# A change to a kernel

A Trainium2 kernel in raw Bass. Each change is traced through the code before it is run; then its result is given, and at the end why.

## The inputs

From the reference program:

~~~python
D_MODEL = 1024
BATCH = 1
SEQ = 512
DEPTH = 1
CHUNK = 64
D_MLSTM = D_MODEL // 2
D_POOL = D_MODEL - D_MLSTM
N_HEADS = 4
HEAD_DIM = D_MLSTM // N_HEADS
CONV_WIDTH = 4
POOL_WINDOWS = (2, 4, 8, 16)
N_POOL_GROUPS = len(POOL_WINDOWS)
POOL_GROUP_DIM = D_POOL // N_POOL_GROUPS
N_EXPERT_GROUPS = 4
EXPERTS_PER_GROUP = 8
N_EXPERTS = N_EXPERT_GROUPS * EXPERTS_PER_GROUP
TOP_K = 2
D_EXPERT = D_MODEL // 2
MOE_BLOCK = 128
EPS = 1e-6
COL_U = 0
COL_V = COL_U + D_MLSTM
COL_O = COL_V + D_MLSTM
COL_I = COL_O + D_MLSTM
COL_F = COL_I + N_HEADS
COL_P = COL_F + N_HEADS
IN_COLS = COL_P + D_POOL
DEPTH_2 = 2
N_A = DEPTH_2 // 2
N_B = DEPTH_2 - N_A
CHUNK_2 = 128
D_GATE = D_MODEL
N_GROUPS = 8
GROUP_DIM = D_GATE // N_GROUPS
N_HEADS_2 = 8
HEAD_DIM_2 = 64
V_DIM = 2 * HEAD_DIM_2
QK_WIDTH = N_HEADS_2 * 2 * HEAD_DIM_2
V_WIDTH = N_HEADS_2 * V_DIM
Q_BLOCK = 128
D_FF = int(math.ceil(8 * D_MODEL / 3 / 256) * 256)
_drawn_inputs = setup_inputs
def setup_inputs(seed=0):
    out = dict(first_inputs(seed))
    for name, value in second_inputs(seed + 1).items():
        if name != "x":
            out[name + "_2"] = value
    return out
def setup_inputs(seed=0):
    import zlib
    import numpy as np
    out = dict(_drawn_inputs(seed))
    spreads = {}
    factors = {'b_igate': 200.0,
     'b_router_group': 3.08,
     'b_router_expert': 2.745,
     'b_norm_2': 3.422,
     'b_lambda_2': 5.873,
     'b_subln_2': 3.441}
    for name, (base, spread) in spreads.items():
        noise = np.random.default_rng([zlib.crc32(name.encode()), seed]).standard_normal(out[name].shape)
        drawn = base * np.exp(spread * noise) if base else spread * noise
        out[name] = jnp.asarray(drawn.astype(out[name].dtype))
    for name, factor in factors.items():
        out[name] = (out[name] * factor).astype(out[name].dtype)
    return out
~~~

## The kernel

This version passes the check below. Parts that the changes do not touch are left out, as marked.

~~~python
from contextlib import ExitStack
import collections
import math
import concourse.bass as bass
from concourse import mybir
F32 = mybir.dt.float32
F32R = mybir.dt.float32r
BF16 = mybir.dt.bfloat16
I32 = mybir.dt.int32
ALU = mybir.AluOpType
ACT = mybir.ActivationFunctionType
AX = mybir.AxisListType.X
P = 128
D = 1024
T = 512
TB = 4
KC = 8
NE = 32
DE = 512
CAP = 128
NOVF = 8
NBLK = NE + NOVF
# ... lines 23 to 27 left out
HALF = 64
# ... lines 29 to 45 left out
    def up(self):
        self.n += 1
        return self.sem, 1
    def now(self):
        return self.sem, self.n
class Ring:
    def __init__(self, S, banks):
        self.S, self.banks, self.groups, self.counts = S, banks, {}, {}
# ... lines 54 to 56 left out
    def plan(self, name, n, freed="bank_act", full="mm", on=None, start=0):
# ... lines 58 to 70 left out
    def bank(self, name, i=0):
        return self.banks[self.groups[name, i][4]]
# ... lines 73 to 75 left out
    def done(self, name, i=0):
        g = self.groups[name, i]
        return self.S(g[2]), g[3]
    def fill(self, name, i=0):
        return self.S(self.groups[name, i][0]), 1
    def free(self, name, i=0):
        return self.S(self.groups[name, i][2]), 1
    def claim(self, e, name, i=0):
        before = self.groups[name, i][5]
# ... lines 85 to 87 left out
class Stream:
    def __init__(self, S):
        self.S, self.items, self.w, self.ends, self.index = S, [], [], {}, {}
        self.raw, self.hi, self.lo = [], [], []
        self.done_by, self.after, self.since, self.quads, self.sums = [], [], {}, [], None
        self.mids = self.halved = 0
        self.ticks, self.at, self.quad_of = [0], [], {}
        self.raw_places, self.raw_last, self.raw_count, self.raw_of = [0, 1], {}, {4: 1, 5: 1, 6: 1, 7: 1, 8: 1, 9: 1, 12: 12, 13: 12, 10: 2, 11: 2, 14: 2, 15: 2}, []
        self.places, self.place_last, self.place_of, self.gain = [0, 1], {}, [], []
        self.split_more = None
# ... lines 98 to 100 left out
        def freed(z):
            if z not in self.raw_last:
                return -1, -1
            done = self.done_by[self.raw_last[z]]
            return len(self.w) + self.raw_last[z] if done < 0 else done, self.raw_last[z]
        place = min(self.raw_places, key=(lambda z: self.raw_last.get(z, -1)) if self.in_turn else freed)
        n = self.raw_count.get(place, 0)
        self.raw_of.append((place, self.raw_last.get(place, -1), n))
        self.raw_last[place], self.raw_count[place] = i, n + 1
# ... lines 110 to 121 left out
        place = min(self.places, key=self.last_in)
# ... lines 123 to 133 left out
    def add(self, name, ap, a, b, gain=None):
# ... lines 135 to 146 left out
        first, over, low, right = items
# ... lines 148 to 162 left out
        place, _, n = self.raw_of[i]
        return self.landed(place), 16 * (n + 1)
    def landed(self, place):
        return self.S({8: "early8", 9: "early9", 12: "ada_in0", 13: "ada_in1"}.get(place, f"load{place}" if place < 8 else f"early{place - 8}"))
    def freed(self, i):
        if i in self.spent:
            return self.spent[i]
        return self.S("w_lo"), self.ticks[self.done_by[i] + 1]
# ... lines 171 to 183 left out
    def block(self, q, k, halves=True):
        items, a, _ = self.quads[q]
        i, at = items[k]
# ... lines 187 to 219 left out
        before = q - 1 if self.wide(q) or q > 0 and self.wide(q - 1) else q - 2
# ... lines 221 to 231 left out
        i, at = items[0]
# ... lines 233 to 239 left out
        e.dma_start(self.block(q, 0, False)[0], self.total(q, False)[0], accum_op=ALU.add).then_inc(self.S("sum3"), 16)
        e.wait_ge(self.S("negated"), 3 * q + 3)
        e.wait_ge(*self.loaded(items[2][0]))
        e.dma_start(self.block(q, 1, False)[0], self.block(q, 2, False)[0], accum_op=ALU.add).then_inc(self.S("sum4"), 16)
    def load(self, e, upto):
        while self.n_load < min(upto, len(self.items)):
            i = self.n_load
            ap = self.items[i]
            place, before, _ = self.raw_of[i]
            if before >= 0:
                e.wait_ge(*self.freed(before))
            if isinstance(ap, tuple):
                position, part = ap
                if position not in self.chosen:
                    self.chosen[position] = self.choose(e, position)
                ap = part(self.chosen[position])
            if len(ap.shape) == 2:
                e.dma_start(self.raw[place][:, :], ap).then_inc(self.landed(place), 16)
                self.n_load += 1
                continue
            n = ap.shape[1] * ap.shape[2]
            e.dma_start(self.raw[place][:, 0:n].rearrange("p (c n) -> p c n", c=ap.shape[1]), ap).then_inc(
                self.landed(place), 16)
            self.n_load += 1
# ... lines 264 to 282 left out
    def high(self, e, upto):
        while self.n_hi < min(upto, len(self.w)):
            i, a, b = self.w[self.n_hi]
            place, before = self.place_of[self.n_hi]
# ... lines 287 to 311 left out
    def low(self, e, upto, halves=2):
        while self.n_lo < min(upto, len(self.w)):
            j, (i, a, b) = self.n_lo, self.w[self.n_lo]
            n = a * b
            z = self.place_of[j][0]
            hi, lo, gain, raws = self.hi[z], self.lo[z], self.gain[j], self.halves(j)
            for h in range(len(raws)):
                c = slice(h * n // len(raws), (h + 1) * n // len(raws))
                if h < self.halved:
                    continue
                if h == halves:
                    self.halved = 1
                    return
                e.wait_ge(self.S("w_hi"), self.ticks[j] + h + 1)
                if gain is None:
                    e.tensor_tensor(lo[:, c], raws[h], hi[:, c].bitcast(F32), ALU.subtract).then_inc(self.S("w_lo"), 1)
                else:
                    raw = self.raw[self.raw_of[i][0]]
                    for k in range(h * a // 2, (h + 1) * a // 2):
                        c = slice(k * b, (k + 1) * b)
                        m = e.scalar_tensor_tensor(out=lo[:, c], in0=raw[:, c], scalar=gain(k), in1=hi[:, c].bitcast(F32),
                                                   op0=ALU.mult, op1=ALU.subtract)
                    m.then_inc(self.S("w_lo"), 1)
            self.halved = 0
            self.n_lo += 1
# ... lines 337 to 345 left out
def program(nc, g, out):
    ctx = ExitStack()
    with ctx:
        scope = [ctx]
        where = {}
        def sb(name, shape, dt=F32):
            t = scope[-1].enter_context(nc.sbuf_tensor(name, shape, dt))
            where[name] = nc.sbuf_base - math.prod(shape[1:]) * (2 if dt == BF16 else 4)
            return t
        def same(name, other, shape, dt=F32, skip=0):
            return nc.alloc_sbuf_tensor_at(name, shape, dt, offset=where[other] + skip)
# ... lines 357 to 360 left out
        S = Sems(nc, ctx)
        R = Ring(S, [ctx.enter_context(nc.psum_tensor(f"ps{i}", [P, 512], F32)) for i in range(8)])
        W = Stream(S)
        def stt(e, o, x, s, y, o1, o2):
            return e.scalar_tensor_tensor(out=o, in0=x, scalar=s, in1=y, op0=o1, op1=o2)
        def mm(e, o, l, r, start, stop):
            return e.matmul(o, l, r, start=start, stop=stop, skip_group_check=True)
# ... lines 368 to 371 left out
        X = sb("X", [P, TB, D])
        XN = sb("XN", [P, TB, D])
        ident = sb("ident", [P, P])
# ... lines 375 to 377 left out
        tmpT = [sb(f"tmpT{i}", [P, 512]) for i in range(2)]
# ... lines 379 to 392 stand in the diff
            W.hi.append(sb(f"whi{i}", [P, SLOT], F32R))
# ... lines 394 to 476 left out
        for x in ("hi", "lo"):
            for z in range(4):
                W.raw.append(same(f"raw_w{x}{z}", f"w{x}{z}", [P, SLOT]))
        SG.append(sb("SGs", [P, DE // 2]))
# ... lines 481 to 493 stand in the diff
        hT2 = [sb("hT2h", [P, KC, T], F32R), sb("hT2l", [P, KC, T], F32R)]
# ... lines 495 to 501 stand in the diff
        YW = sb("YW", [P, D])
        YB = [YW[:, :], tmpT[1][:, :]]
# ... lines 504 to 509 left out
        W.sums = same("sums", "tmpT0", [P, 2 * D])[:, :]
# ... lines 511 to 530 left out
        EARLY.append(same("early4", "whi1", [P, SLOT])[:, :])
        PART5 = [EG[:, 0:D], acc[1][:, :], acc[0][:, :]] + [EARLY[3 + k // 2][:, k % 2 * D:k % 2 * D + D] for k in range(5)]
        AS = [W.raw[2][:, 0:D], W.raw[2][:, D:2 * D]]
# ... lines 534 to 539 stand in the diff
# ... lines 540 to 550 left out
# ... lines 551 to 557 stand in the diff
            return 0 if big(n) else 1
        def alike(n):
            return n - 4 if big(n) else n - 2 if big(n - 1) else n - 1
        def expert_piece(n, weight, q):
            def rows(w):
# ... lines 563 to 572 left out
        weights = {"eg": "w_expert_gate", "eu": "w_expert_up", "ed": "w_expert_down"}
# ... lines 574 to 579 left out
        used = [x for n in range(NE) for x in in_order_of_use(n)] + [("ed", NE - 1, 0), ("ed", NE - 1, 1)]
        used[4:8] = used[6:8] + used[4:6]
# ... lines 582 to 588 stand in the diff
                expert_items(n, short)
        W.raw_places, W.in_turn = [0, 1, 2, 3], False
# ... lines 591 to 629 left out
        W.places = [0, 1, 2, 3]
# ... lines 631 to 633 left out
        W.places = [0, 1, 2]
# ... lines 635 to 643 left out
        def t_plan(name, freed, item=None):
# ... lines 645 to 652 left out
        A_, V_ = "bank_act", "bank_vec"
# ... lines 654 to 676 left out
        for kc, bank in ((5, 7), (6, 2), (7, 3)):
# ... lines 678 to 727 left out
        def pieces_plan(short, n, name, banks, freed):
            R.plan(name, banks, freed)
            W.mid_whole(W.plain[f"{short}{n}"][0])
            W.spent[W.plain[f"{short}{n}"][1]] = R.full(name, banks - 1)
        for n in range(NE + 1):
            if n > 0:
                R.plan(f"et{n - 1}", 1, V_)
# ... lines 735 to 741 stand in the diff
                pieces_plan("eu", n, f"eu{n}", 1, V_)
        for j in W.index["gv"]:
# ... lines 744 to 783 left out
        freed = [R.groups["tf3", kc][4] for kc in range(KC)]
# ... lines 785 to 815 left out
        for tb, z in enumerate((rest, rest, keys, keys)):
            R.plan(f"ao0.{tb}", 1, V_, on=z)
        for tb, z in enumerate((keys, rest, rest, keys)):
# ... lines 819 to 824 left out
        R.turn = collections.deque(sorted(R.turn, key=lambda z: (z == late, z in turned or z in sums)))
# ... lines 826 to 828 left out
        row = 0
# ... lines 830 to 891 left out
        def idle_pe(e, b, n, a=4):
            for _ in range(n):
                mm(e, b[:, 0:a * P].rearrange("p (a n) -> p a n", a=a), ident[:, :], ident[:, :].unsqueeze(1).broadcast_to([P, a, P]),
                   True, True)
# ... lines 896 to 1206 left out
                e.tensor_tensor(GF[:, hs], GF[:, hs], R.bank("ada5", h)[:, :], ALU.add).then_inc(*R.free("ada5", h))
# ... lines 1208 to 1259 left out
        def mix_out_pe(e, kcs, tbs, between=None):
# ... lines 1261 to 1414 left out
        def rows_wo_pe(e, tb, between=None):
# ... lines 1416 to 1435 left out
        def logits_pe(e, tb, kcs=range(KC)):
# ... lines 1437 to 1615 left out
        def first_vec(e, own):
            e.memset(onesf[:, :], 1.0).then_inc(S("c_vec"), 1)
            e.memset(epst[:, 0:1], EPS).then_inc(S("c_vec"), 1)
            e.memset(epst[:, 1:2], -0.5).then_inc(S("c_vec"), 1)
            e.memset(oneb[:, :], 1.0).then_inc(S("c_vec"), 1)
            for a in AR:
# ... lines 1622 to 1628 stand in the diff
# ... lines 1629 to 1787 left out
                e.tensor_tensor(UC[h], UC[h], SO[h], ALU.mult).then_inc(S("hh"), 1)
# ... lines 1789 to 2014 left out
            e.tensor_tensor(small[:, 36:40], small[:, 32:36], sx(7), ALU.mult).then_inc(S("gates"), 1)
# ... lines 2016 to 2028 left out
            e.tensor_copy(CT[:, :], CV[:, :]).then_inc(S("table"), 1)
        def first_pool(e, own):
# ... lines 2031 to 2043 left out
            e.affine_select(out=sv, in_=sv, compare_op=ALU.not_equal, fill=1.0, base=0,
                            pattern=[[1, 4], [0, P]], channel_multiplier=-1).then_inc(S("c_pool"), 1)
# ... lines 2046 to 2048 left out
            e.affine_select(out=tri[:, :], in_=tri[:, :], compare_op=ALU.is_gt, fill=0.0, base=0,
                            pattern=[[1, P]], channel_multiplier=-1).then_inc(S("c_pool"), 1)
# ... lines 2051 to 2112 left out
        def fetch(e, n):
# ... lines 2114 to 2116 left out
            e.indirect_dma_start(out=XN[0:h, n % 4, :], out_offset=None, in_=xn_d,
                                 in_offset=bass.IndirectOffsetOnAxis(ap=TOK[0:h, n:n + 1], axis=0),
                                 bounds_check=T - 1, oob_is_err=False).then_inc(S(f"rows{n % 4}"), 16)
        def spread(e, n):
            z = n % 2
            if not big(n):
                if n == 1:
                    e.wait_ge(S("gates"), 3)
                e.wait_ge(*R.done(f"ey{n}"))
                e.indirect_dma_start(out=y_d.rearrange("a (b n) -> (a b) n", b=2),
                                     out_offset=bass.IndirectOffsetOnAxis(ap=D2[:, n:n + 1], axis=0),
                                     in_=YB[z][:, 0:512], in_offset=None, bounds_check=4 * T - 1, oob_is_err=False).then_inc(S(f"y_out{z}"), 16)
                return
            e.wait_ge(*R.done(f"ey{n}", 1))
            e.indirect_dma_start(out=y_d, out_offset=bass.IndirectOffsetOnAxis(ap=DST[:, n:n + 1], axis=0),
                                 in_=YB[z], in_offset=None, bounds_check=2 * T - 1, oob_is_err=False).then_inc(S(f"y_out{z}"), 16)
        def experts_pool(e, own):
# ... lines 2134 to 2137 left out
            e.wait_ge(S("gates"), 1)
            e.dma_start(gate_d.rearrange("(p i) o -> p (i o)", p=P), small[:, 32:40]).then_inc(S("gates_out"), 16)
            e.wait_ge(S("y_zero"), 16)
# ... lines 2141 to 2156 stand in the diff
            e.dma_start(BSP[:, :, :].rearrange("p g t -> p (g t)"),
# ... lines 2158 to 2168 stand in the diff
                e.affine_select(out=WSN[q], in_=WSN[q], compare_op=ALU.is_ge, fill=0.0, base=0,
                                pattern=[[0, 4], [-1, P]], channel_multiplier=1).then_inc(S("ws_masked"), 1)
# ... lines 2171 to 2187 stand in the diff
            e.wait_ge(*own.now())
            for k in range(2):
# ... lines 2190 to 2206 stand in the diff
                e.wait_ge(S("ws_masked"), q + 1)
                for k in range(4):
                    i = e.transpose(b[:, k * P:(k + 1) * P], WSN[q][:, k, :], ident[:, :])
                i.then_inc(*R.fill("ws", q))
        def gating_act(e):
            for q in range(2):
                e.wait_ge(*R.full("ws", q))
                e.activation(WS[:, 4 * q:4 * q + 4, :], R.bank("ws", q)[:, :].rearrange("p (c n) -> p c n", c=4),
                             ACT.Copy).then_inc(*R.free("ws", q))
        def every(x, c):
            return x.rearrange("p (r c) -> p c r", c=c)
        def turn_pe(e, n):
            e.wait_ge(S(f"rows{n % 4}"), 16 * (n // 4 + 1))
# ... lines 2220 to 2261 left out
                    i.then_inc(*R.fill(f"{name}{n}"))
# ... lines 2263 to 2269 stand in the diff
                i = e.transpose(b[:, k * P:(k + 1) * P], x[:, k, :], ident[:, :])
            i.then_inc(*R.fill(f"et{n}"))
        def rows_out_pe(e, n):
            by = [R.claim(e, f"ey{n}", 0), R.claim(e, f"ey{n}", 1)]
            e.wait_ge(*R.done(f"et{n}"))
            for q, item in enumerate(W.plain[f"ed{n}"]):
                w = W.raw_part(item, 2)
                e.wait_ge(*W.loaded(item))
                for hh in range(2):
# ... lines 2279 to 2281 left out
                    if q == 1:
                        i.then_inc(*R.fill(f"ey{n}", hh))
                if q == 0:
                    i.then_inc(S("w_used"), 1)
# ... lines 2286 to 2292 stand in the diff
                e.wait_ge(*W.loaded(item))
# ... lines 2294 to 2299 left out
                else:
                    i.then_inc(*R.fill(f"ey{n}"))
# ... lines 2302 to 2313 left out
        AHEAD = W.index["gv"][2]
# ... lines 2315 to 2321 left out
        def half_turn_vec(e, n):
            e.wait_ge(*R.full(f"x{n}"))
# ... lines 2324 to 2336 stand in the diff
                    e.wait_ge(*R.done(f"eu{alike(n)}"))
                else:
                    e.wait_ge(S("table"), 1)
                e.wait_ge(*R.full(f"eg{n}"))
                x = SG[kind(n)]
# ... lines 2342 to 2351 stand in the diff
            ada5_vec(e)
            def gated(n):
                e.wait_ge(*R.full(f"et{n}"))
                if n > 0:
                    e.wait_ge(*R.full(f"ey{alike(n)}", 1))
                e.tensor_copy(GTs[:, :, :], R.bank(f"et{n}")[:, :].rearrange("p (c n) -> p c n", c=4)).then_inc(*R.free(f"et{n}"))
            def half_gated(n):
                e.wait_ge(*R.full(f"et{n}"))
                if n > 1:
                    e.wait_ge(*R.full(f"ey{alike(n)}"))
# ... lines 2362 to 2369 left out
            for n in range(NE):
                if n > 0 and big(n - 1):
# ... lines 2372 to 2389 stand in the diff
            for n in range(NOVF):
                r = e.alloc_register(f"more{n}")
                e.reg_load(r, CT[0:1, NOVF:NOVF + 1])
# ... lines 2393 to 2395 left out
                if n == 0:
# ... lines 2397 to 2403 stand in the diff
            def body(n):
                r = e.alloc_register(f"expert{n}")
                e.reg_load(r, CT[0:1, n:n + 1])
                v = e.snap(r, min_val=0, max_val=NE - 1)
                for i in range(6):
# ... lines 2409 to 2415 left out
                    else:
                        w = g["w_expert_down"][0][bass.ds(v, 1), :, :]
# ... lines 2418 to 2445 stand in the diff
                e.wait_ge(S("more_rows"), 16 * (n + 1))
                for kc in range(KC):
                    i = e.transpose(banks[kc // 4][:, kc % 4 * P:(kc % 4 + 1) * P], XN[:, 0, kc * P:(kc + 1) * P], ident[:, :])
                i.then_inc(S("more_turned"), 1)
# ... lines 2450 to 2463 left out
                for q in range(2):
                    t = 6 * n + 4 + q
                    e.wait_ge(S(f"more_load{t % 2}"), 16 * (t // 2 + 1))
                    for hh in range(2):
                        for k in range(2):
# ... lines 2469 to 2475 stand in the diff
                e.wait_ge(S("more_used"), 6 * n + 4)
                e.activation(SOo[:, :], banks[2][:, :], ACT.Silu).then_inc(S("more_silu"), 1)
            more(e, body)
        def more_vec(e):
            def body(n):
                e.wait_ge(S("more_turned"), n + 1)
                for half in range(2):
                    e.tensor_copy(XO[:, 4 * half:4 * half + 4, :],
                                  banks[half][:, :].rearrange("p (c n) -> p c n", c=4)).then_inc(S("more_x"), 1)
                e.wait_ge(S("more_silu"), n + 1)
                e.tensor_tensor(SOo[:, :], SOo[:, :], banks[3][:, :], ALU.mult).then_inc(S("more_g"), 1)
                e.wait_ge(S("more_gt"), n + 1)
# ... lines 2488 to 2504 stand in the diff
                    rows = slice(HALF * h, HALF * (h + 1))
                    mm(e, bs[h][:, :], HOT[rows, tb * P:(tb + 1) * P], YB[1][rows, :], False, True).then_inc(*R.fill("jn", 2 * tb + h))
        def join_vec(e, own):
            def second(tb):
                e.wait_ge(S("rstd"), 8 + 2 * tb + 1)
                e.tensor_scalar(XN[:, tb, :], XN[:, tb, :], small[:, 8 + tb:9 + tb], None, ALU.mult).then_inc(S("xn"), 1)
# ... lines 2511 to 2536 stand in the diff
            e.wait_ge(S("rstd"), 14)
# ... lines 2538 to 2543 stand in the diff
                stt(e, X[:, tb, :], X[:, tb, :], small[:, 20 + tb:21 + tb], FGa[:, :], ALU.mult, ALU.mult)
        def join_act(e, own):
# ... lines 2546 to 2552 stand in the diff
                e.wait_ge(S("xn"), GAINED[tb])
                square(DUMP[2 * tb % 4 + 1], XN[:, tb, :], 4 + tb, "mean_sq")
            tb = TB - 1
# ... lines 2556 to 2562 stand in the diff
# ... lines 2563 to 2589 left out
        def gmlp_pool(e, own):
            join_pool(e, own)
            gating_pool(e)
            for tb in range(TB):
# ... lines 2594 to 2600 stand in the diff
# ... lines 2601 to 2725 left out
            def up(n, m, p):
                j = up_pieces(l, n)[m]
                w, x = W.parts(j), rows_in(hT, p)
                b = R.claim(e, f"up{l}.{n}.{p}")
                e.wait_ge(*W.lowered(j))
                if n == 1 and p in SUM_ORDER:
                    e.wait_ge(S("left_lo"), 16 + left_before(l) + SUM_ORDER.index(p) + 1)
                for k in range(2):
                    for kc in range(4):
                        i = mm3(e, b[:, k * 256:(k + 1) * 256], [y[:, kc, k * P:(k + 1) * P] for y in w], [y[:, kc, :] for y in x],
                                k == 0 and kc == 0 and p in (1, 5, 2), kc == 3)
                i.then_inc(*R.fill(f"up{l}.{n}.{p}"))
# ... lines 2738 to 2782 left out
            def up(n, m, p):
                at = chunks(n)
                if p == 1:
                    copy(n, p, FA[:, at, EARLY_T])
                if p == 5:
                    if n > 1:
                        e.wait_ge(*gated(l, n - 1, 2))
                    copy(n, p, LATE[1][:, :, :])
                if p == 6:
                    copy(n, p, LATE[0][:, :, :])
                if p == 4:
                    e.wait_ge(*R.done(f"up{l}.{n}.2"))
                    e.activation(FA[:, at, EARLY_T], FA[:, at, EARLY_T], ACT.Silu).then_inc(S("silu"), 1)
                    e.wait_ge(*R.full(f"up{l}.{n}.4"))
                    e.activation(FA[:, at, LATE_T], two(R.bank(f"up{l}.{n}.4")), ACT.Silu).then_inc(*R.free(f"up{l}.{n}.4"))
# ... lines 2798 to 2867 left out
            def low(gi, a, m, lo=0, hi=None):
                k, p = 7 * (gi % 3) + m, ORDER[m]
                cs = slice(lo, a if hi is None else hi)
                e.wait_ge(S("left_hi"), splits(l, gi, m, 0 if hi is not None else 1))
                lo, x, hi = operand(1, k, a)[:, cs, :], left(p, a)[:, cs, :], operand(0, k, a)[:, cs, :].bitcast(F32)
                if p == 5:
                    stt(e, lo, x, -1.0, hi, ALU.mult, ALU.subtract).then_inc(S("left_lo"), 1)
                else:
                    e.tensor_tensor(lo, x, hi, ALU.subtract).then_inc(S("left_lo"), 1)
# ... lines 2877 to 3426 left out
        def attn_vec(e, own):
# ... lines 3428 to 3452 left out
            def scale(h):
# ... lines 3454 to 3458 left out
            def low(h):
                e.wait_ge(S("mx_hi"), h + 1)
                stt(e, MX[1][:, h, :], R.bank(f"an{h}")[:, :], ls[:, 6:7], MX[0][:, h, :].bitcast(F32), ALU.mult,
                    ALU.subtract).then_inc(*R.free(f"an{h}"))
# ... lines 3463 to 3543 left out
        W.choose = choose
        W.n_load = W.n_hi = W.n_lo = 0
        block = ctx.enter_context(nc.Block())
        LAST = 576
        @block.sync
        def _(e):
            first_sync(e)
            e.wait_ge(*R.full("rk"))
            e.wait_ge(S("chosen"), 3)
# ... lines 3553 to 3564 stand in the diff
# ... lines 3565 to 3567 left out
            e.dma_start(GF[:, :], g["final_norm_2"].partition_broadcast(P)).then_inc(S("final_in"), 16)
            e.wait_ge(S("x_last"), TB + 1)
            e.dma_start(out[0, 3 * P:, 0:LAST], X[:, 3, 0:LAST]).then_inc(S("out"), 16)
        @block.tensor
# ... lines 3572 to 3578 stand in the diff
            ffn_pe(e, 1, hT5, 4)
        @block.scalar
# ... lines 3581 to 3666 left out
~~~

## The check

Each version is built for the chip and then run in the instruction-level simulator with its race detector on. The run must end, and the outputs must be finite and agree with the reference within bounds. A version can fail by a data race, a semaphore race, a deadlock, NaN or inf, wrong values, a read of memory that it has not written, or a refusal by the build. The simulator fills memory that was never written with NaN and refuses most reads of bytes that still belong to an earlier tile.

## Change 1, to the kernel above

~~~diff
--- before.py
+++ after.py
@@ -379,14 +379,13 @@
         GF = sb("GF", [P, D])
         small = sb("small", [P, 64])
         LASTG = sb("LASTG", [P, 4])
-        LASTI = sb("LASTI", [P, 4], I32)
         RB = sb("RB", [P, 36])
         WR = sb("WR", [P, KC, 36])
         DST = sb("DST", [P, NBLK], I32)
         CT = sb("CT", [1, NOVF + 1], I32)
         TOK = sb("TOK", [P, NBLK], I32)
         ORD = sb("ORD", [P, 1], I32)
-        LT = sb("LT", [P, 1], I32)
+        LT = sb("LT", [P, 2], I32)
         for i in range(3):
             W.raw.append(sb(f"raw{i}", [P, SLOT]))
         for i in range(2):
@@ -481,13 +480,15 @@
         GM.append(sb("GMs", [P, DE // 2]))
         DD, D2 = (sb(x, [P, NE], I32) for x in ("DD", "D2"))
         DF = sb("DF", [P, NE])
+        GI = [sb(f"GI{i}", [P, NBLK], I32) for i in range(4)]
+        GIF = [sb(f"GIF{i}", [P, NBLK]) for i in range(2)]
         pop()
         push()
         RWt = [sb(f"RW{i}", [P, 4, DE]) for i in range(2)]
         XO = sb("XO", [P, KC, P])
         SOo = sb("SOo", [P, DE])
-        GO = sb("GO", [P, TB, P])
-        YO = sb("YO", [P, D])
+        YO = same("YO", "raw6", [P, D])
+        GO = same("GO", "raw6", [P, TB, P], skip=4096)
         pop()
         push()
         UT = sb("UT", [P, KC, T])
@@ -495,7 +496,8 @@
         WS = sb("WS", [P, 8, P])
         BSP = sb("BSP", [P, 8, P])
         FGa = sb("FGa", [P, D])
-        DG = sb("DG", [P, 2, TB, P])
+        HOTB = sb("HOTB", [P, T])
+        GF2 = sb("GF2", [P, 512])
         Y2 = [[XN[:, 2 * tb + k, :] for k in range(2)] for tb in range(2)]
         Y2.append([same(f"Y2{i}", "raw7", [P, D], skip=4096 * i)[:, :] for i in range(2)])
         Y2.append([same(f"Y2{2 + i}", "raw5", [P, D], skip=4096 * i)[:, :] for i in range(2)])
@@ -534,6 +536,8 @@
         DUMP = [UT[:, 2 * i:2 * i + 2, :].rearrange("p a n -> p (a n)") for i in range(4)]
         HOT = tmpT[0]
         HOTI = same("HOTI", "FGa", [P, T], I32)
+        MOREI = same("MOREI", "XN", [P, T], I32, skip=4096)
+        MOREH, MOREG = XN[:, 2, 0:T], XN[:, 3, 0:2]
         gate_d = nc.dram_tensor("gate_d", [2 * T, 1], F32, kind="Internal").ap()
         xn_d = nc.dram_tensor("xn_d", [T, D], F32, kind="Internal").ap()
         y_d = nc.dram_tensor("y_d", [2 * T, D], F32, kind="Internal").ap()
@@ -551,7 +555,7 @@
         for h in (0, 512):
             for k in (4, 0):
                 n_item("wo", g["w_out"][0], k, 4, h)
-        W.split_more = len(W.w)
+        W.split_more = len(W.w) + 2
         def big(n):
             return n % 4 == 0
         def kind(n):
@@ -582,7 +586,7 @@
         pieces_in(*used[0:2])
         W.raw_places, W.in_turn = [0, 1, 2, 4, 5, 6, 3, 7, 8, 9, 12, 13, 10, 11, 14, 15], True
         pieces_in(*used[2:-8])
-        W.raw_places = [4, 6, 10, 11, 14, 15]
+        W.raw_places, W.raw_kept = [0, 1, 2, 3, 4, 6, 10, 11, 14, 15], dict(W.raw_last)
         pieces_in(*used[-8:])
         for n in range(NE):
             for short in ("eg", "eu", "ed"):
@@ -735,7 +739,7 @@
             if n < NE:
                 pieces_plan("eg", n, f"eg{n}", 1, A_)
             if n > 0:
-                pieces_plan("ed", n - 1, f"ey{n - 1}", 2 if big(n - 1) else 1, A_)
+                pieces_plan("ed", n - 1, f"ey{n - 1}", 2 if big(n - 1) else 1, V_)
             if n + 1 < NE:
                 R.plan(f"x{n + 1}", 2 if big(n + 1) else 1, V_)
             if n < NE:
@@ -1622,7 +1626,7 @@
                 e.memset(a[:, :].bitcast(F32), 0.0).then_inc(S("c_vec"), 1)
             e.memset(PT[:, :, 0:16], 0.0).then_inc(S("c_vec"), 1)
             e.memset(ZR[:, :], 0.0).then_inc(S("c_vec"), 1)
-            e.memset(LASTG[:, 0:1], 0.0).then_inc(S("c_vec"), 1)
+            e.memset(LASTG[:, 0:2], 0.0).then_inc(S("c_vec"), 1)
             e.wait_ge(*R.done("vc"))
             ada_early(e, own, 1)
             e.wait_ge(*R.full("vt"))
@@ -2141,16 +2145,15 @@
             e.wait_ge(S("tokens"), 1)
             for h in (0, HALF):
                 e.dma_start(DD[h:h + HALF, :], DST[0:HALF, 0:NE]).then_inc(S("twice"), 16)
-                e.dma_start(LT[h:h + HALF, :], TOK[0:HALF, NE - 1:NE]).then_inc(S("twice"), 16)
+                e.dma_start(LT[h:h + HALF, :], TOK[0:HALF, NE - 2:NE]).then_inc(S("twice"), 16)
             for n in range(NE):
                 if n + 4 < NE:
                     fetch(e, n + 4)
-                if n < NE - 1:
+                if n < NE - 2:
                     spread(e, n)
-                if n == 8:
-                    gates_pool(e)
                 if n == 12:
                     last_rows_pool(e, own)
+            add_rows_pool(e, own)
         WSN = [z[:, :].rearrange("p (g s) -> p g s", g=4) for z in tmpT]
         def gating_loads_act(e):
             e.wait_ge(*R.full("jn", 2 * TB - 1))
@@ -2158,11 +2161,6 @@
                         g["a_b_sp_2"][0].rearrange("g t -> (g t)").partition_broadcast(P)).then_inc(S("bsp"), 16)
             for q in range(2):
                 e.dma_start(WSN[q], g["a_w_sp_2"][0, 4 * q:4 * q + 4].rearrange("g t s -> t g s")).then_inc(S(f"wsn{q}"), 16)
-        def gates_pool(e):
-            for k in range(2):
-                for tb in range(TB):
-                    e.tensor_scalar(DG[:, k, tb, :], ident[:, :], small[:, 32 + 4 * k + tb:33 + 4 * k + tb], None, ALU.mult).then_inc(
-                        S("weights"), 1)
         def gating_pool(e):
             for q in range(2):
                 e.wait_ge(S(f"wsn{q}"), 16)
@@ -2171,17 +2169,21 @@
         def last_rows_pool(e, own):
             e.wait_ge(S("gates_out"), 16)
             e.wait_ge(S("gates"), 4)
-            e.indirect_dma_start(out=LASTG[:, 0:1], out_offset=None, in_=gate_d,
-                                 in_offset=bass.IndirectOffsetOnAxis(ap=LASTI[:, 2:3], axis=0),
-                                 bounds_check=2 * T - 1, oob_is_err=False).then_inc(S("gates_in"), 16)
+            for i, at in enumerate((NE - 2, NE - 1)):
+                e.indirect_dma_start(out=LASTG[:, i:i + 1], out_offset=None, in_=gate_d,
+                                     in_offset=bass.IndirectOffsetOnAxis(ap=GI[3][:, at:at + 1], axis=0),
+                                     bounds_check=2 * T - 1, oob_is_err=False).then_inc(S("gates_in"), 16)
             e.iota(HOTI[:, :], pattern=[[1, T]], base=0, channel_multiplier=0).then_inc(*own.up())
             e.wait_ge(S("twice"), 64)
-            e.tensor_copy(LASTG[:, 1:2], LT[:, :]).then_inc(*own.up())
+            e.tensor_copy(LASTG[:, 2:4], LT[:, :]).then_inc(*own.up())
             e.wait_ge(*own.now())
             e.tensor_copy(HOT[:, :], HOTI[:, :]).then_inc(*own.up())
-            e.wait_ge(*own.now())
-            e.wait_ge(S("gates_in"), 16)
-            e.tensor_scalar(HOT[:, :], HOT[:, :], LASTG[:, 1:2], LASTG[:, 0:1], ALU.is_equal, ALU.mult).then_inc(S("weights"), 1)
+            e.tensor_copy(HOTB[:, :], HOTI[:, :]).then_inc(*own.up())
+            e.wait_ge(*own.now())
+            e.wait_ge(S("gates_in"), 32)
+            for i, x in enumerate((HOTB, HOT)):
+                e.tensor_scalar(x[:, :], x[:, :], LASTG[:, 2 + i:3 + i], LASTG[:, i:i + 1], ALU.is_equal, ALU.mult).then_inc(
+                    S("weights"), 1)
         def half_rows_vec(e, own):
             e.wait_ge(S("twice"), 64)
             e.tensor_copy(DF[:, :], DD[:, :]).then_inc(*own.up())
@@ -2190,17 +2192,21 @@
                 hs = slice(HALF * k, HALF * (k + 1))
                 e.tensor_scalar(D2[hs, :], DF[hs, :], 2.0, float(k), ALU.mult, ALU.add).then_inc(S("gates"), 1)
         def last_rows_vec(e, own):
-            d, row, block = DD[:, NE - 1:NE], LASTI[:, 0:1], LASTI[:, 1:2]
+            d, row, block, at = (x[:, :] for x in GI)
+            e.tensor_copy(d[:, 0:NE], DD[:, :]).then_inc(*own.up())
+            e.tensor_copy(d[:, NE:NBLK], DST[:, NE:NBLK]).then_inc(*own.up())
+            e.wait_ge(*own.now())
             e.tensor_scalar(row, d, P - 1, None, ALU.bitwise_and).then_inc(*own.up())
             e.wait_ge(*own.now())
             e.tensor_tensor(block, d, row, ALU.subtract).then_inc(*own.up())
             e.wait_ge(*own.now())
-            e.tensor_copy(LASTG[:, 2:4], LASTI[:, 0:2]).then_inc(*own.up())
-            e.wait_ge(*own.now())
-            e.tensor_scalar(LASTG[:, 2:3], LASTG[:, 2:3], 8.0, None, ALU.mult).then_inc(*own.up())
-            e.tensor_scalar(LASTG[:, 3:4], LASTG[:, 3:4], 1.0 / P, None, ALU.mult).then_inc(*own.up())
-            e.wait_ge(*own.now())
-            e.tensor_tensor(LASTI[:, 2:3], LASTG[:, 2:3], LASTG[:, 3:4], ALU.add).then_inc(S("gates"), 1)
+            e.tensor_copy(GIF[0][:, :], row).then_inc(*own.up())
+            e.tensor_copy(GIF[1][:, :], block).then_inc(*own.up())
+            e.wait_ge(*own.now())
+            e.tensor_scalar(GIF[0][:, :], GIF[0][:, :], 8.0, None, ALU.mult).then_inc(*own.up())
+            e.tensor_scalar(GIF[1][:, :], GIF[1][:, :], 1.0 / P, None, ALU.mult).then_inc(*own.up())
+            e.wait_ge(*own.now())
+            e.tensor_tensor(at, GIF[0][:, :], GIF[1][:, :], ALU.add).then_inc(S("gates"), 1)
         def gating_pe(e):
             for q in range(2):
                 b = R.claim(e, "ws", q)
@@ -2263,7 +2269,7 @@
         def turn_gated_pe(e, n):
             b = R.claim(e, f"et{n}")
             if n == NE - 1:
-                idle_pe(e, b, 2)
+                idle_pe(e, b, 1)
             e.wait_ge(*R.done(f"eu{n}"))
             x = every(GM[kind(n)][:, :], 4 if big(n) else 2)
             for k in range(x.shape[1]):
@@ -2286,7 +2292,7 @@
         def half_rows_out_pe(e, n):
             b = R.claim(e, f"ey{n}")
             if n == NE - 1:
-                idle_pe(e, b, 2)
+                idle_pe(e, b, 1)
             e.wait_ge(*R.done(f"et{n}"))
             for q, item in enumerate(W.plain[f"ed{n}"]):
                 w = W.raw_part(item, 2)
@@ -2324,13 +2330,15 @@
             if n >= 2:
                 e.wait_ge(*R.full(f"eu{n - 2}"))
             e.tensor_copy(XS[n % 2][:, :, :], R.bank(f"x{n}")[:, :].rearrange("p (c n) -> p c n", c=KC)).then_inc(*R.free(f"x{n}"))
-        def out_act(e, n):
+        def out_vec(e, n):
             z = n % 2
             if n >= 2:
                 e.wait_ge(S(f"y_out{z}"), 16 * (n // 2))
             for hh in range(2 if big(n) else 1):
+                hs = slice(hh * 512, (hh + 1) * 512)
                 e.wait_ge(*R.full(f"ey{n}", hh))
-                e.activation(YB[z][:, hh * 512:(hh + 1) * 512], R.bank(f"ey{n}", hh)[:, :], ACT.Copy).then_inc(*R.free(f"ey{n}", hh))
+                e.tensor_tensor(YB[z][:, hs], R.bank(f"ey{n}", hh)[:, :], GF[:, hs] if big(n) else GF2[:, :], ALU.mult).then_inc(
+                    *R.free(f"ey{n}", hh))
         def experts_act(e, own):
             def silu(n):
                 if n > 1:
@@ -2342,10 +2350,28 @@
                 e.activation(x[:, :], R.bank(f"eg{n}")[:, 0:x.shape[1]], ACT.Silu).then_inc(*R.free(f"eg{n}"))
             for n in range(NE):
                 silu(n)
-                if n > 0:
-                    out_act(e, n - 1)
-            out_act(e, NE - 1)
+            scale_rows_act(e)
             W.high(e, AHEAD)
+        def rows_added(tb, k):
+            return (S("xa"), 2 * tb + k + 1) if tb < 2 else (S("early4"), 32 + 1 + k)
+        def add_rows_vec(e, *tbs):
+            for k in range(2):
+                for tb in tbs:
+                    if k == 0:
+                        e.wait_ge(S(f"y_in{tb}"), 32)
+                    else:
+                        e.wait_ge(*rows_added(tb, 0))
+                    stt(e, X[:, tb, :], Y2[tb][k], small[:, 32 + 4 * k + tb:33 + 4 * k + tb], X[:, tb, :], ALU.mult, ALU.add).then_inc(
+                        rows_added(tb, k)[0], 1)
+        def scale_rows_act(e):
+            e.wait_ge(S("y_in3"), 32)
+            for k in range(2):
+                e.activation(Y2[3][k], Y2[3][k], ACT.Copy, scale=small[:, 35 + 4 * k:36 + 4 * k]).then_inc(S("early0"), 1)
+        def add_rows_pool(e, own):
+            e.wait_ge(S("early0"), 32 + 2)
+            e.tensor_tensor(Y2[3][0], Y2[3][0], Y2[3][1], ALU.add).then_inc(*own.up())
+            e.wait_ge(*own.now())
+            e.tensor_tensor(X[:, 3, :], X[:, 3, :], Y2[3][0], ALU.add).then_inc(S("early1"), 1)
         def experts_vec(e, own):
             turn_vec(e, 0)
             table_vec(e, own)
@@ -2372,18 +2398,37 @@
                     gated(n - 1)
                 elif n > 0:
                     half_gated(n - 1)
+                if n > 0:
+                    out_vec(e, n - 1)
                 if n + 1 < NE and big(n + 1):
                     turn_vec(e, n + 1)
                 elif n + 1 < NE:
                     half_turn_vec(e, n + 1)
                 product(n)
+                if n == 0:
+                    e.wait_ge(*R.done("ada5", 1))
+                    for h in range(2):
+                        rows = slice(HALF * h, HALF * (h + 1))
+                        e.tensor_copy(GF2[rows, :], GF[rows, h * 512:(h + 1) * 512]).then_inc(*own.up())
+                    e.wait_ge(*own.now())
                 if n == 1:
                     half_rows_vec(e, own)
                 if n == 4:
                     last_rows_vec(e, own)
             half_gated(NE - 1)
-            W.low(e, AHEAD)
+            add_rows_vec(e, 0)
+            out_vec(e, NE - 1)
+            add_rows_vec(e, 1)
         banks = R.banks
+        def more_or_join_pe(e):
+            e.wait_ge(S("table"), 1)
+            r = e.alloc_register("none_more")
+            e.reg_load(r, CT[0:1, 7:8])
+            with e.If_eq(r, NOVF):
+                join_pe(e)
+            with e.Else():
+                more_pe(e)
+                join_pe(e)
         def more(e, body):
             e.wait_ge(S("table"), 1)
             open_ = []
@@ -2397,7 +2442,7 @@
                     e.wait_ge(*R.done(f"ey{NE - 1}"))
                     e.wait_ge(*R.done(f"et{NE - 1}"))
                 body(n)
-                e.wait_ge(S("more_y"), 16 * (n + 1))
+                e.wait_ge(S("xa"), 4 + 8 * (n + 1))
             for x in reversed(open_):
                 x.__exit__(None, None, None)
         def more_sync(e):
@@ -2418,28 +2463,31 @@
                         w = w.rearrange("a (c p) n -> p (a c) n", p=P)[:, 2 * (i - 4):2 * (i - 4) + 2, :]
                         dst = RWt[t % 2][:, :, :].rearrange("p (a b) n -> p a (b n)", a=2)
                     e.dma_start(dst, w).then_inc(S(f"more_load{t % 2}"), 16)
-                e.wait_ge(S("more_y"), 16 * (n + 1))
-                pairs_sync(e, lambda tb: S("y_again"))
             more(e, body)
-        def pairs_sync(e, landed):
-            for tb in range(TB):
+        def pairs_sync(e, *tbs):
+            for tb in tbs:
                 for k in range(2):
                     r = k * T + tb * P
-                    e.dma_start(Y2[tb][k], y_d[r:r + P, :]).then_inc(landed(tb), 16)
+                    e.dma_start(Y2[tb][k], y_d[r:r + P, :]).then_inc(S(f"y_in{tb}"), 16)
         def more_pool(e):
             def body(n):
                 if n == 0:
-                    for tb in range(TB):
-                        e.wait_ge(S(f"y_in{tb}"), 32)
-                else:
-                    e.wait_ge(S("y_again"), 128 * n)
-                    e.wait_ge(S("more_turned"), n)
+                    e.wait_ge(S("xa"), 4)
+                block = slice(NE + n, NE + n + 1)
                 e.indirect_dma_start(out=XN[:, 0, :], out_offset=None, in_=xn_d,
-                                     in_offset=bass.IndirectOffsetOnAxis(ap=TOK[:, NE + n:NE + n + 1], axis=0),
+                                     in_offset=bass.IndirectOffsetOnAxis(ap=TOK[:, block], axis=0),
                                      bounds_check=T - 1, oob_is_err=False).then_inc(S("more_rows"), 16)
-                e.wait_ge(S("more_yo"), 2 * n + 2)
-                e.indirect_dma_start(out=y_d, out_offset=bass.IndirectOffsetOnAxis(ap=DST[:, NE + n:NE + n + 1], axis=0),
-                                     in_=YO[:, :], in_offset=None, bounds_check=2 * T - 1, oob_is_err=False).then_inc(S("more_y"), 16)
+                e.memset(MOREG[:, 0:1], 0.0).then_inc(S("more_step"), 1)
+                e.tensor_copy(MOREG[:, 1:2], TOK[:, block]).then_inc(S("more_step"), 1)
+                e.iota(MOREI[:, :], pattern=[[1, T]], base=0, channel_multiplier=0).then_inc(S("more_step"), 1)
+                e.wait_ge(S("more_step"), 4 * n + 3)
+                e.indirect_dma_start(out=MOREG[:, 0:1], out_offset=None, in_=gate_d,
+                                     in_offset=bass.IndirectOffsetOnAxis(ap=GI[3][:, block], axis=0),
+                                     bounds_check=2 * T - 1, oob_is_err=False).then_inc(S("gates_in"), 16)
+                e.tensor_copy(MOREH, MOREI[:, :]).then_inc(S("more_step"), 1)
+                e.wait_ge(S("more_step"), 4 * n + 4)
+                e.wait_ge(S("gates_in"), 32 + 16 * (n + 1))
+                e.tensor_scalar(MOREH, MOREH, MOREG[:, 1:2], MOREG[:, 0:1], ALU.is_equal, ALU.mult).then_inc(S("weights"), 1)
             more(e, body)
         def more_pe(e):
             def body(n):
@@ -2469,7 +2517,12 @@
                             kc = 2 * q + k
                             last = mm(e, banks[5 + hh][:, :], GO[:, kc, :], RWt[t % 2][:, 2 * k + hh, :], kc == 0, kc == 3)
                     last.then_inc(S("more_used"), 1)
-                e.wait_ge(S("y_again"), 128 * (n + 1))
+                e.wait_ge(S("weights"), 2 + n + 1)
+                e.wait_ge(S("more_yo"), 2 * n + 2)
+                for tb in range(TB):
+                    for h in range(2):
+                        mm(e, banks[2 * tb + h][:, :], MOREH[:, tb * P:(tb + 1) * P], YO[:, h * 512:(h + 1) * 512], True, True).then_inc(
+                            S("more_join"), 1)
             more(e, body)
         def more_act(e):
             def body(n):
@@ -2488,17 +2541,26 @@
                 e.tensor_copy(GO[:, :, :], banks[4][:, :].rearrange("p (c n) -> p c n", c=4)).then_inc(S("more_go"), 1)
                 e.wait_ge(S("more_used"), 6 * n + 6)
                 for hh in range(2):
-                    e.tensor_copy(YO[:, hh * 512:(hh + 1) * 512], banks[5 + hh][:, :]).then_inc(S("more_yo"), 1)
+                    hs = slice(hh * 512, (hh + 1) * 512)
+                    e.tensor_tensor(YO[:, hs], banks[5 + hh][:, :], GF[:, hs], ALU.mult).then_inc(S("more_yo"), 1)
+                e.wait_ge(S("xa"), 4 + 8 * n)
+                if n == 0:
+                    e.wait_ge(S("early1"), 32 + 1)
+                for tb in range(TB):
+                    for h in range(2):
+                        hs = slice(h * 512, (h + 1) * 512)
+                        e.wait_ge(S("more_join"), 8 * n + 2 * tb + h + 1)
+                        e.tensor_tensor(X[:, tb, hs], X[:, tb, hs], banks[2 * tb + h][:, :], ALU.add).then_inc(S("xa"), 1)
             more(e, body)
         GAINED, SECOND = {0: 9, 1: 10, 2: 12, 3: 13}, {0: 11, 1: 14, 2: 15, 3: 16}
         def join_pe(e):
-            e.wait_ge(S("weights"), 2 * TB + 1)
+            e.wait_ge(S("weights"), 2)
+            e.wait_ge(*R.done(f"ey{NE - 2}"))
             for tb in range(TB):
                 bs = [R.claim(e, "jn", 2 * tb + h) for h in range(2)]
-                e.wait_ge(S(f"y_in{tb}"), 32)
                 for h in range(2):
-                    for k in range(2):
-                        mm(e, bs[h][:, :], DG[:, k, tb, :], Y2[tb][k][:, h * 512:(h + 1) * 512], k == 0, False)
+                    rows = slice(HALF * h, HALF * (h + 1))
+                    mm(e, bs[h][:, :], HOTB[rows, tb * P:(tb + 1) * P], YB[0][rows, 0:512], True, False)
                 if tb == 0:
                     e.wait_ge(*R.done(f"ey{NE - 1}"))
                 for h in range(2):
@@ -2511,26 +2573,26 @@
             def joined(tb, h):
                 hs = slice(h * 512, (h + 1) * 512)
                 e.wait_ge(*R.full("jn", 2 * tb + h))
-                e.tensor_tensor(XN[:, tb, hs], R.bank("jn", 2 * tb + h)[:, :], GF[:, hs], ALU.mult).then_inc(*R.free("jn", 2 * tb + h))
-            e.wait_ge(*R.done("ada5", 1))
+                e.tensor_tensor(X[:, tb, hs], X[:, tb, hs], R.bank("jn", 2 * tb + h)[:, :], ALU.add).then_inc(*R.free("jn", 2 * tb + h))
+            e.wait_ge(S("xa"), 4)
             for tb in range(TB - 1):
+                if tb == 2:
+                    add_rows_vec(e, 2)
+                    e.wait_ge(*rows_added(2, 1))
                 joined(tb, 0)
                 joined(tb, 1)
                 e.wait_ge(*R.done("jn", 2 * tb + 1))
-                e.tensor_tensor(X[:, tb, :], X[:, tb, :], XN[:, tb, :], ALU.add).then_inc(S("xa"), 1)
-                e.wait_ge(S("xa"), tb + 1)
                 if tb == 0:
                     e.wait_ge(S("final_in"), 16)
                 e.tensor_tensor(XN[:, tb, :], X[:, tb, :], FGa[:, :], ALU.mult).then_inc(S("xn"), 1)
                 if tb == 1:
                     second(0)
             tb = TB - 1
+            e.wait_ge(S("early1"), 32 + 1)
             for h, signal in enumerate(("xn_half", "xn")):
                 hs = slice(h * 512, (h + 1) * 512)
                 joined(tb, h)
                 e.wait_ge(*R.done("jn", 2 * tb + h))
-                e.tensor_tensor(X[:, tb, hs], X[:, tb, hs], XN[:, tb, hs], ALU.add).then_inc(S("xa"), 1)
-                e.wait_ge(S("xa"), tb + h + 1)
                 e.tensor_tensor(XN[:, tb, hs], X[:, tb, hs], FGa[:, hs], ALU.mult).then_inc(S(signal), 1)
             second(1)
             second(2)
@@ -2538,6 +2600,7 @@
             for h, signal in enumerate(("xn_half", "xn")):
                 hs = slice(h * 512, (h + 1) * 512)
                 e.tensor_scalar(XN[:, tb, hs], XN[:, tb, hs], small[:, 8 + tb:9 + tb], None, ALU.mult).then_inc(S(signal), 1)
+            W.low(e, W.index["gv"][1])
         def last_vec(e):
             for tb in range(TB):
                 e.wait_ge(S("rstd"), (10, 12, 15, 16)[tb])
@@ -2546,7 +2609,7 @@
             def square(dump, x, at, signal):
                 e.activation(dump, x, ACT.Square, scale=D ** -0.5, accum_out=small[:, at:at + 1]).then_inc(S(signal), 1)
             for tb in range(TB - 1):
-                e.wait_ge(S("xa"), tb + 1)
+                e.wait_ge(*R.done("jn", 2 * tb + 1))
                 if tb >= 2:
                     e.wait_ge(S("mean_sq"), 8 + 2 * tb - 2)
                 square(DUMP[2 * tb % 4], X[:, tb, :], tb, "mean_sq")
@@ -2556,7 +2619,7 @@
             e.wait_ge(S("mean_sq"), 8 + 2 * tb - 2)
             for h, (at, signal) in enumerate(((24, "half_sq"), (tb, "mean_sq"))):
                 hs = slice(h * 512, (h + 1) * 512)
-                e.wait_ge(S("xa"), tb + h + 1)
+                e.wait_ge(*R.done("jn", 2 * tb + h))
                 square(DUMP[2][:, hs], X[:, tb, hs], at, signal)
                 e.wait_ge(*((S("xn_half"), 1) if h == 0 else (S("xn"), GAINED[tb])))
                 square(DUMP[3][:, hs], XN[:, tb, hs], at + (1 if h == 0 else 4), signal)
@@ -2594,7 +2657,6 @@
                 e.wait_ge(S("v_sum"), tb + 1)
                 root_pool(e, own, small[:, 44 + tb:45 + tb], small[:, 12 + tb:13 + tb], "v_root")
         def gmlp_pe(e):
-            join_pe(e)
             late_features_pe(e, 1)
             for h in range(2):
                 n_pe(e, W.index["gv"][2 * h:2 * h + 2], f"gv{h}", hT2, 0, KC, (lambda kc: feature(e, 1, kc)) if h == 0 else None)
@@ -3553,12 +3615,17 @@
             more_at = W.w[W.index["gv"][0]][0]
             W.load(e, min(i for i, x in enumerate(W.raw_of) if x[0] == 10))
             e.wait_ge(*R.full("ada5", 1))
-            W.load(e, more_at + 2)
+            W.load(e, more_at - 8)
+            e.wait_ge(S("weights"), 2)
+            e.dma_start(FGa[:, :], g["final_g"].partition_broadcast(P)).then_inc(S("final_in"), 16)
+            W.load(e, more_at)
             e.wait_ge(*R.full(f"x{NE - 1}"))
-            e.wait_ge(S("y_out0"), 16 * (NE // 2))
+            e.wait_ge(S("y_out0"), 16 * (NE // 2 - 1))
             e.wait_ge(S("y_out1"), 16 * (NE // 2 - 1))
-            pairs_sync(e, lambda tb: S(f"y_in{tb}"))
-            e.dma_start(FGa[:, :], g["final_g"].partition_broadcast(P)).then_inc(S("final_in"), 16)
+            pairs_sync(e, 0, 1)
+            for place in (7, 5):
+                e.wait_ge(*W.freed(W.raw_kept[place]))
+            pairs_sync(e, 2, 3)
             W.load(e, more_at + 4)
             more_sync(e)
             W.load(e, len(W.items))
@@ -3572,7 +3639,7 @@
         def _(e):
             first_pe(e)
             experts_pe(e)
-            more_pe(e)
+            more_or_join_pe(e)
             gmlp_pe(e)
             ffn_pe(e, 0, hT3, 2)
             attn_pe(e)
~~~

### Trace

1. The diff, in order.
   - LASTI goes, LT gets two columns, and GI (4×160 B) and GIF (2×160 B) join the expert scope.
   - YO and GO move onto raw6. DG (4096 B) becomes HOTB plus GF2 (2048 B each). MOREI, MOREH and MOREG lie in XN.
   - `W.split_more` moves by 2, and the last eight expert pieces get places 0-3 as well.
   - ey banks are freed by `bank_vec`, and LASTG's memset covers two columns.
   - Pool stops spreading experts 30 and 31 and adds X[3]. `gates_pool` goes.
   - `out_act` becomes `out_vec`, which multiplies by the gate GF.
   - Row sums move to VectorE, ScalarE and Pool, signalled by xa, early4, early0 and early1.
   - `more` scatters through matmuls instead of y_d. The join adds only experts 30 and 31.
   - The sync engine loads FGa earlier and pairs in two parts. PE branches between join and more+join.

2. Bank order. `bank_vec` counts follow plan order: et{n-1}, ey{n-1}, x{n+1}, eu{n}. VectorE at n runs `gated(n-1)`, `out_vec(e, n - 1)`, the turn of n+1, then `product(n)`. The ending is `half_gated(NE - 1)`, then `out_vec(e, NE - 1)`, which matches et31, ey31. A big expert frees two banks in both lists. The counts agree.

3. Does `out_vec` deadlock against y_out? Expert 2 waits y_out0 ≥ 16, given by spread(0), which needs only done(ey0). Expert 30 waits 240, the 15 spreads of 0..28; expert 31 waits 240, those of 1..29. `if n < NE - 2` issues exactly these. The sync engine's `NE // 2 - 1` = 15 on both agrees.

4. Who writes GF2? At n=0, after `done("ada5", 1)`, rows 0-63 take GF columns 0-511 and rows 64-127 take 512-1023, with an own wait. A small expert's YB holds the same split, matching D2 = 2·DST + k. Expert 0 is big and uses GF. GF2 is written before expert 1's use; its address lies just below YW, which is already YB[0] in this phase.

5. Gates. twice totals 4×16 = 64. `last_rows_vec` at n=4 comes after `half_rows_vec` waited for 64; its steps each have an own wait. Index = 8·(d mod 128) + d/128 matches `"(p i) o -> p (i o)"`. The sum raises gates to 4, which Pool awaits. gates_in gets two DMAs and the wait is the full 32, so partial sums of two DMAs on one semaphore cannot pass it. LASTG columns 0 and 1 were zeroed, and `is_equal` against the iota 0 to 511 gives rows whose token is out of range weight 0. LT column 0 is expert 30, used with HOTB and YB[0]; column 1 is expert 31, HOT and YB[1].

6. FGa shares bytes with HOTI and is now loaded during the experts. Both copies of HOTI precede `own.now()`, and weights reaches 2 only after that. The sync engine waits `S("weights"), 2` before the DMA. Closed. That wait sits after item more_at − 8, while Pool needs only progress to about expert 12, so no cycle arises.

7. Pairs. Y2[0] and Y2[1] are all four XN slots, loaded after x31 is full. Y2[2] and Y2[3] are raw7 and raw5; the last eight pieces exclude both, and `W.freed(W.raw_kept[place])` waits for their last users. y_in{tb} reaches 32 after both halves.

8. Row sums. For tb 0: xa 1, then k=1 waits xa 1 and raises 2. For tb 1: 3 and 4. For tb 2: early4 33, then 34, with its own wait. The base 32 depends on early loads partly left out; the Stream maps places 8, 9, 12 and 13 to other semaphores, so these names get no later stream loads. For tb 3, ScalarE waits y_in3 ≥ 32 and scales in place, early0 34; Pool adds both with an own wait, early1 33. Pool touches SBUF only, legal.

9. Are y_d rows of experts 30, 31 and overflow blocks defined? Those are never scattered, and Pool waits y_zero 16 before. They read as zero and come in by matmul.

10. Join. PE waits weights 2, done(ey30) for YB[0], then done(ey31) before the HOT matmuls. Rows 0-63 and 64-127 each contract K=64, start (HOTB) then stop (HOT), each half in its own claimed bank. VectorE waits xa 4, and early1 33 before X[3]. `joined` adds into X and frees the bank; XN = X·FGa follows a wait on done(jn), and final_in. ScalarE now waits done(jn), raised by the X write itself. The removed weighting by GF in `joined` is made up by `out_vec`, so the algebra holds.

11. Overflow. Pool starts at xa 4, when XN slots are read out. more_step runs 3 then 4 per trip; weights reaches 2+n+1. For n=0 PE awaits 3 and more_yo 2, so banks 5 and 6 are evacuated before the eight join matmuls overwrite all banks. VectorE makes eight xa increments: 12, matched by `4 + 8 * (n + 1)`. For n=1: 20. YO (4096 B) and GO (2048 B at 4096) fit raw6. GI must survive the new scope: RWt, XO and SOo are 22 KiB, and GI is the last allocation of the expert scope, whose full size is left out; the printed lines show no overlap.

12. The PE branch. `CT[0:1, 7:8]` against NOVF is an odd test for "no overflow". If false, Else runs `more_pe`, which tests the count itself, then join: right either way. If true while overflow exists, PE would skip and the others hang. The lines filling CT are left out, so no failure follows from what is printed.

13. `W.low` now converts only up to gv[1], at the end of the join; the remaining conversion falls to gmlp code left out, and Stream counters continue from `n_lo`. The split point is set before gv items are added, so the gv items all see the moved value.

14. Operands: `out_vec` has one PSUM input and one SBUF input; two pointer scalars are both fp32. The Trainium skill limits a VectorE instruction to one PSUM tensor input, and this keeps to it.

15. No fault follows from the printed lines. The riskiest new access is the FGa load over HOTI, closed by `e.wait_ge(S("weights"), 2)`; the residual risk is the CT[7] test and the unseen early-semaphore bases. A pass is forecast.

Verdict before the run: it passes the check (chance of passing: 75 in 100).

### Result

The version passed the check. It also gave the right result on a Trainium2 chip.

## Why change 1 passed

A near version read memory that it had not written, or went out of bounds:

~~~text
RuntimeError: Attempt to read data for sbuf tensor Y22_62 (id: 149) accessed memory that's potentially conflicting with
  - raw5 (line 352, 
~~~

From that version to this one:

~~~diff
--- before.py
+++ after.py
@@ -2354,5 +2354,5 @@
             W.high(e, AHEAD)
         def rows_added(tb, k):
-            return (S("xa"), tb + 1 + 2 * k) if tb < 2 else (S("early8"), 16 + 1 + k)
+            return (S("xa"), 2 * tb + k + 1) if tb < 2 else (S("early4"), 32 + 1 + k)
         def add_rows_vec(e, *tbs):
             for k in range(2):
@@ -2367,10 +2367,10 @@
             e.wait_ge(S("y_in3"), 32)
             for k in range(2):
-                e.activation(Y2[3][k], Y2[3][k], ACT.Copy, scale=small[:, 35 + 4 * k:36 + 4 * k]).then_inc(S("early9"), 1)
+                e.activation(Y2[3][k], Y2[3][k], ACT.Copy, scale=small[:, 35 + 4 * k:36 + 4 * k]).then_inc(S("early0"), 1)
         def add_rows_pool(e, own):
-            e.wait_ge(S("early9"), 16 + 2)
+            e.wait_ge(S("early0"), 32 + 2)
             e.tensor_tensor(Y2[3][0], Y2[3][0], Y2[3][1], ALU.add).then_inc(*own.up())
             e.wait_ge(*own.now())
-            e.tensor_tensor(X[:, 3, :], X[:, 3, :], Y2[3][0], ALU.add).then_inc(S("early7"), 1)
+            e.tensor_tensor(X[:, 3, :], X[:, 3, :], Y2[3][0], ALU.add).then_inc(S("early1"), 1)
         def experts_vec(e, own):
             turn_vec(e, 0)
@@ -2546,5 +2546,5 @@
                 e.wait_ge(S("xa"), 4 + 8 * n)
                 if n == 0:
-                    e.wait_ge(S("early7"), 16 + 1)
+                    e.wait_ge(S("early1"), 32 + 1)
                 for tb in range(TB):
                     for h in range(2):
@@ -2589,5 +2589,5 @@
                     second(0)
             tb = TB - 1
-            e.wait_ge(S("early7"), 16 + 1)
+            e.wait_ge(S("early1"), 32 + 1)
             for h, signal in enumerate(("xn_half", "xn")):
                 hs = slice(h * 512, (h + 1) * 512)
~~~

The easiest place to break is the hand-over of X[3]'s row sum: the sync engine loads `Y2[3]` over raw5, ScalarE scales it, and Pool adds it. Pool's only guard is `e.wait_ge(S("early0"), 32 + 2)`.

The near version guarded it with `e.wait_ge(S("early9"), 16 + 2)`. In `landed`, place 9 signals "early9", and place 9 is among the expert stream's places. Its `raw_count` starts at 1, so the first stream load there already takes early9 to 32, above 18. Pool could therefore pass before the pairs had landed.

`same(f"Y2{2 + i}", "raw5", ...)` makes Y22 equal to `Y2[3][0]`. The message says a read of Y22 met bytes still belonging to raw5. In the printed lines only ScalarE and Pool read Y22, and ScalarE first waits `y_in3`, so the reader is Pool.

"early8" (place 8) and "early7" (place 15) had the same flaw. The passing names "early0", "early1" and "early4" are outside what `landed` returns: places 8, 9 and 12 are redirected to other names.

The near xa formula was also weak. For tb 1, k 1 it waited 2, which tb 0 had already reached; now it waits 3.

The rule comes from the code: a count guards a producer only if no other increments can reach it before the producer is done. The base 32 is set in left-out lines.

The trace in hindsight. Step 8 decided it: it saw that `landed` redirects places 8, 9 and 12, so the new names get no stream loads.

Step 1 is false in "Pool stops spreading experts 30 and 31": the old `if n < NE - 1` already left out 31, so only 30 is new.

Step 11 is false in "GI is the last allocation of the expert scope": the two GIF tensors follow it.

Step 15 named the FGa load as riskiest; the near run points to the row-sum semaphores.

Steps 8 (base 32), 11 (scope size), 12 (CT[7]) and 13 (later conversion) rested on left-out lines. The pass settles the base for this input. It settles the scope only if an overflow block ran, since RWt, XO and SOo are written only then, and which branch of `more_or_join_pe` it took is not printed.

To carry over. When a change reuses a semaphore name for a new hand-over, list every place that `landed` maps to that name and check that stream loads cannot reach the awaited count first.
